# A change to a kernel

A Trainium2 kernel in Tile for eight cores. Each change is traced through the code before it is run; then its result is given, and at the end why.

## The inputs

From the reference program:

~~~python
D_MODEL = 1024
BATCH = 1
SEQ = 1024
DEPTH = 1
DEC_BATCH = 1
DEC_SEQ = 1024
PAST_LEN = 128
GRID_W = 64
GLA_HEADS = 4
GLA_DK = 64
GLA_DV = 128
GLA_KEY = GLA_HEADS * GLA_DK
GLA_VAL = GLA_HEADS * GLA_DV
GLA_RANK = 16
GLA_TAU = 16.0
GLA_CHUNK = 64
POOL_GROUPS = 4
POOL_GC = 64
POOL_WIDTH = POOL_GROUPS * POOL_GC
POOL_WINDOWS = (2, 4, 8, 16)
NA_HEADS = 4
NA_HD = 64
NA_WIDTH = NA_HEADS * NA_HD
NA_WIN_R = 8
NA_WIN_C = 16
N_BRANCH = 3
D_FF = -(-8 * D_MODEL // (3 * 256)) * 256
DEEPNORM_ALPHA = (2 * DEPTH) ** 0.25
DEEPNORM_BETA = (8 * DEPTH) ** -0.25
LN_EPS = 1e-5
RMS_EPS = 1e-6
IN_SIZES = (GLA_KEY, GLA_KEY, GLA_VAL, GLA_VAL, 2 * GLA_RANK, POOL_WIDTH, 3 * NA_WIDTH, N_BRANCH * D_MODEL)
D_IN = sum(IN_SIZES)
IN_OFFSETS = [int(v) for v in np.cumsum(IN_SIZES)[:-1]]
kernel_name = 'hybrid_gla_pool_natten_encoder'
_first_inputs = setup_float32
_narrow_inputs = setup_float32
~~~

The reference program's inputs, by name, type and shape, before any split over the cores:

~~~text
x_prompt: bfloat16 [1, 1024, 1024]
x_sample: bfloat16 [1, 1024, 1024]
w_in: bfloat16 [1, 1024, 5664]
gla_up_f: bfloat16 [1, 16, 256]
gla_up_b: bfloat16 [1, 16, 256]
gla_bias_f: bfloat16 [1, 256]
gla_bias_b: bfloat16 [1, 256]
gla_norm: bfloat16 [1, 128]
pool_w: bfloat16 [1, 4, 64, 64]
pool_scale: bfloat16 [1, 256]
na_rpb: bfloat16 [1, 4, 15, 31]
w_br_a: bfloat16 [1, 512, 1024]
w_br_b: bfloat16 [1, 256, 1024]
w_br_c: bfloat16 [1, 256, 1024]
w_out: bfloat16 [1, 1024, 1024]
ln1_g: bfloat16 [1, 1024]
ln1_b: bfloat16 [1, 1024]
w_gate: bfloat16 [1, 1024, 2816]
w_up: bfloat16 [1, 1024, 2816]
w_down: bfloat16 [1, 2816, 1024]
ln2_g: bfloat16 [1, 1024]
ln2_b: bfloat16 [1, 1024]
~~~

## The kernel

This version passes the check below.

~~~python
import numpy as np
import ml_dtypes
import concourse.bass as bass
import concourse.tile as tile
from concourse import mybir
from concourse.libnrt import PhysicalAddress
from concourse.replica_groups import get_dma_mask_from_physical, logical_to_physical_core_id
BF = mybir.dt.bfloat16
F32 = mybir.dt.float32
U8 = mybir.dt.uint8
AF = mybir.ActivationFunctionType
OP = mybir.AluOpType
ALPHA = 2.0 ** 0.25
NEG = -1.0e30
KB = 1024
GROUPS = [list(range(8))]
def input_shard_spec():
    return {}
def _consts():
    ident = np.eye(128, dtype=np.float32)
    m = np.arange(128)[:, None]
    l = np.arange(128)[None, :]
    same = (m // 64) == (l // 64)
    maskf = (same & (m <= l)).astype(np.uint8)
    maskb = (same & (m >= l)).astype(np.uint8)
    band = np.zeros((4, 128, 5, 128), np.float32)
    for gi, w in enumerate((2, 4, 8, 16)):
        full = np.zeros((1024, 1024), np.float32)
        for t in range(1024):
            lo = max(t - w // 2, 0)
            hi = min(t + w - w // 2, 1024)
            full[lo:hi, t] = 1.0 / (hi - lo)
            full[t, t] -= 1.0
        band[gi, :, 0] = full[0:128, 0:128]
        band[gi, :, 1] = full[128:256, 128:256]
        band[gi, :, 2] = full[896:1024, 896:1024]
        band[gi, :, 3] = full[0:128, 128:256]
        band[gi, :, 4] = full[256:384, 128:256]
    colm = np.full((128, 3, 32), NEG, np.float32)
    rowm = np.full((128, 2, 12), NEG, np.float32)
    starts = (0, 8, 24, 32)
    for p in range(128):
        rq, cq = p // 16, p % 16
        for gt, g in enumerate((0, 1, 3)):
            c = 16 * g + cq
            c0 = min(max(c - 8, 0), 48)
            for ck in range(32):
                ca = starts[g] + ck
                if c0 <= ca < c0 + 16:
                    colm[p, gt, ck] = 0.0
        for half in range(2):
            r = rq + 8 * half
            r0 = min(max(r - 4, 0), 8)
            for rk in range(12):
                ra = rk + 4 * half
                if r0 <= ra < r0 + 8:
                    rowm[p, half, rk] = 0.0
    bf = lambda a: np.ascontiguousarray(a).astype(ml_dtypes.bfloat16)
    return bf(ident), maskf, maskb, bf(band.reshape(4, 128, 640)), bf(colm[::-1].reshape(128, 96)), bf(rowm[::-1].reshape(128, 24)), bf(ident[::-1])
def kernel(tc, ins, outs):
    nc = tc.nc
    pe, act, dve, pool_e, sp = nc.tensor, nc.scalar, nc.vector, nc.gpsimd, nc.sync
    pid = nc.partition_id()
    seq = pid // 4
    hd = pid % 4
    c_ident, c_mf, c_mb, c_band, c_col, c_row, c_flip = _consts()
    d_flip = nc.inline_tensor(c_flip, name="c_flip")
    d_ident = nc.inline_tensor(c_ident, name="c_ident")
    d_mf = nc.inline_tensor(c_mf, name="c_mf")
    d_mb = nc.inline_tensor(c_mb, name="c_mb")
    d_band = nc.inline_tensor(c_band, name="c_band")
    d_col = nc.inline_tensor(c_col, name="c_col")
    d_row = nc.inline_tensor(c_row, name="c_row")
    w_in = ins["w_in"]
    with tc.manual_schedule(engines={mybir.EngineType.SP}), tc.sbuf_pool(name="big", bufs=1) as sb, tc.psum_pool(name="ps", bufs=1) as ps, \
            tc.tile_pool(name="dr", bufs=1, space=bass.MemoryType.DRAM) as dr:
        def T(name, shape, dt, off):
            return sb.tile(shape, dt, name=name, offset=off)
        def PM(name):
            return ps.tile([128, 512], F32, name=name, tag="m", bufs=3)
        def PS(name):
            return ps.tile([128, 512], F32, name=name, tag="s", bufs=2)
        def PG(name):
            return ps.tile([128, 512], F32, name=name, tag="g", bufs=3)
        def PMB(name):
            return ps.tile([128, 1024], BF, name=name, tag="m", bufs=3)
        def PSB(name):
            return ps.tile([128, 1024], BF, name=name, tag="s", bufs=2)
        cur = [0]
        def A(name, shape, dt):
            n = int(np.prod(shape[1:])) * (4 if dt == F32 else 2 if dt == BF else 1)
            n = (n + 31) // 32 * 32
            t = T(name, shape, dt, cur[0])
            cur[0] += n
            return t
        ident = A("ident", [128, 128], BF)
        flip = A("flip", [128, 128], BF)
        ones = A("ones", [128, 128], BF)
        maskf = A("maskf", [128, 128], U8)
        maskb = A("maskb", [128, 128], U8)
        band = A("band", [128, 640], BF)
        upw = A("upw", [128, 128], BF)
        gnormb = A("gnormb", [128, 1], BF)
        gnorm = A("gnorm", [128, 1], F32)
        pscb = A("pscb", [128, 1], BF)
        psc = A("psc", [128, 1], F32)
        poolw = A("poolw", [64, 64], BF)
        epsr = A("epsr", [128, 1], F32)
        mhalf = A("mhalf", [128, 1], F32)
        g1c = A("g1c", [128, 8], F32)
        b1c = A("b1c", [128, 8], F32)
        g1cb = A("g1cb", [128, 8], BF)
        b1cb = A("b1cb", [128, 8], BF)
        small = A("small", [128, 128], F32)
        lnbc = A("lnbc", [128, 4, 1024], BF)
        assert cur[0] <= 14 * KB, cur[0]
        OFF_XO = 14 * KB
        OFF_WB = 22 * KB
        OFF_G = 54 * KB
        OFF_C = 102 * KB
        OFF_W = 117 * KB
        x_own = T("x_own", [128, 2, 1024], BF, OFF_XO)
        xoT = T("xoT", [128, 8, 256], BF, OFF_XO + 4 * KB)
        wbra = T("wbra", [128, 4, 1024], BF, OFF_WB)
        wbn = T("wbn", [128, 4, 1024], BF, OFF_WB + 8 * KB)
        wout = T("wout", [128, 8, 1024], BF, OFF_WB + 16 * KB)
        gw = [T(f"gw{j}", [128, 8, 512], BF, OFF_G + j * 8 * KB) for j in range(6)]
        tg = T("tg", [128, 24, 256], BF, OFF_C)
        xs = [T(f"xs{i}", [128, 1024], BF, OFF_W + i * 2 * KB) for i in range(8)]
        xT = T("xT", [128, 8, 1024], BF, OFF_W + 16 * KB)
        wp = T("wp", [128, 8, 704], BF, OFF_W + 32 * KB)
        M0 = OFF_W + 43 * KB
        M1 = M0 + 9 * KB
        rst = T("rst", [128, 1024], BF, M1 + 12 * KB)
        zt = dr.tile([23, 64], BF, name="zt")
        ez = T("ez", [128, 2, 12, 48], BF, M0)
        tb = T("tb", [128, 2, 3, 384], BF, M0 + 3 * KB)
        colm = T("colm", [128, 3, 32], BF, M0 + 8 * KB)
        rowm = T("rowm", [128, 2, 12], BF, M0 + 8 * KB + 256)
        zero = T("zero", [32, 64], BF, M0 + 8 * KB + 512)
        warm = T("warm", [128, 512], BF, OFF_C + 12 * KB)
        dve.memset(zero[:], 0.0)
        pool_e.dma_start(out=zt[:, :], in_=zero[0:23, :])
        pool_e.dma_start(out=colm[:], in_=d_col[:, :].rearrange("p (g c) -> p g c", g=3))
        pool_e.dma_start(out=rowm[:], in_=d_row[:, :].rearrange("p (g c) -> p g c", g=2))
        pool_e.dma_start(out=zt[4:19, 16:47], in_=ins["na_rpb"][0, bass.ds(hd, 1), :, :].rearrange("a r c -> (a r) c"))
        dve.memset(warm[:], 0.0)
        dve.memset(upw[:], 0.0)
        act.preload_act_table_set("natural_log_exp_and_others")
        pw0 = PS("pw0")
        for z in range(10):
            pe.matmul(pw0[:], lhsT=warm[:, 0:128], rhs=warm[:], start=True, stop=True)
        dve.memset(rst[:], 1.0)
        dve.memset(rst[0:64].rearrange("p (n l) -> p n l", l=64)[:, :, 0:1], 0.0)
        dve.memset(rst[64:128].rearrange("p (n l) -> p n l", l=64)[:, :, 63:64], 0.0)
        col = lambda ap: ap.rearrange("a d -> d a")
        pool_e.memset(mhalf[:], -0.5)
        def ld_wp(dst, base, n):
            src = w_in[0, :, 1536:1568] if base is None else w_in[0, :, bass.ds(hd * n + base, n)]
            sp.dma_start(out=wp[:, :, dst:dst + n], in_=src.rearrange("(k p) c -> p k c", p=128))
        def ld_first(nm):
            for i in range(8):
                if i == 4:
                    ld_wp(320, None, 32)
                    ld_wp(256, 2336, 64)
                sp.dma_start(out=xs[i][:], in_=ins[nm][0, i * 128:(i + 1) * 128, :])
        sp.dma_start(out=ident[:], in_=d_ident[:, :])
        with tc.If(pid < 4) as cmp:
            ld_first("x_prompt")
        with cmp.Else():
            ld_first("x_sample")
        zap = zt[:, :]
        def ld_ez(half, eng):
            for a in range(8):
                src = bass.AP(zap.tensor, zap.offset + (a + (4 if half == 0 else 0)) * 64, [[1, 16], [64, 12], [1, 48]])
                eng.dma_start(out=ez[a * 16:(a + 1) * 16, half], in_=src)
        ld_ez(0, pool_e)
        sp.dma_start(out=upw[64:80, 0:64], in_=ins["gla_up_f"][0, :, bass.ds(hd * 64, 64)])
        sp.dma_start(out=upw[80:96, 64:128], in_=ins["gla_up_b"][0, :, bass.ds(hd * 64, 64)])
        sp.dma_start(out=upw[96:97, 0:64], in_=ins["gla_bias_f"][:, bass.ds(hd * 64, 64)])
        sp.dma_start(out=upw[96:97, 64:128], in_=ins["gla_bias_b"][:, bass.ds(hd * 64, 64)])
        for seg in ((0, 0, 64), (64, 256, 64), (512, 512, 128), (640, 1568, 64), (384, 1824, 64), (448, 2080, 64), (128, 1024, 128)):
            ld_wp(*seg)
        sp.dma_start(out=maskf[:], in_=d_mf[:, :])
        sp.dma_start(out=maskb[:], in_=d_mb[:, :])
        sp.dma_start(out=flip[:], in_=d_flip[:, :])
        sp.dma_start(out=band[:], in_=d_band[bass.ds(hd, 1)].rearrange("a p c -> (a p) c"))
        sp.dma_start(out=poolw[:], in_=ins["pool_w"][0, bass.ds(hd, 1)].rearrange("a p c -> (a p) c"))
        sp.dma_start(out=pscb[0:64, :], in_=col(ins["pool_scale"][:, bass.ds(hd * 64, 64)]))
        sp.dma_start(out=gnormb[:], in_=col(ins["gla_norm"][:, :]))
        for half in range(2):
            for gt in range(3):
                o = tb[:, half, gt].rearrange("p (r c) -> p r c", c=32)
                pool_e.tensor_tensor(out=o, in0=rowm[:, half].unsqueeze(2).to_broadcast([128, 12, 32]),
                                     in1=colm[:, gt].unsqueeze(1).to_broadcast([128, 12, 32]), op=OP.add)
        dve.memset(ones[:], 1.0 / 128.0)
        dve.memset(epsr[:], 1e-6)
        pool_e.tensor_copy(out=gnorm[:], in_=gnormb[:])
        pool_e.tensor_scalar(out=gnorm[:], in0=gnorm[:], scalar1=64.0, scalar2=None, op0=OP.mult)
        pool_e.tensor_copy(out=psc[0:64, :], in_=pscb[0:64, :])
        own = bass.ds(pid * 128, 128)
        sp.dma_start(out=x_own[:, 0, :], in_=ins["x_prompt"][0, own, :])
        sp.dma_start(out=x_own[:, 1, :], in_=ins["x_sample"][0, own, :])
        for j in range(6):
            if j == 2:
                ld_ez(1, sp)
            sp.dma_start(out=gw[j][:], in_=w_in[0, :, 2592 + 512 * j:2592 + 512 * (j + 1)].rearrange("(k p) c -> p k c", p=128))
        sp.dma_start(out=wbra[:], in_=ins["w_br_a"][0].rearrange("(k p) c -> p k c", p=128))
        sp.dma_start(out=wbn[0:64], in_=ins["w_br_b"][0].rearrange("(k p) c -> p k c", p=64))
        sp.dma_start(out=wbn[64:128], in_=ins["w_br_c"][0].rearrange("(k p) c -> p k c", p=64))
        for j, nm in enumerate(("ln1_g", "ln1_b", "ln2_g", "ln2_b")):
            sp.dma_start(out=lnbc[:, j, :], in_=ins[nm][0, :].partition_broadcast(128))
        sp.dma_start(out=g1cb[:], in_=ins["ln1_g"][0, :].rearrange("(k p) -> p k", p=128), allow_slow_non_contiguous=True)
        sp.dma_start(out=b1cb[:], in_=ins["ln1_b"][0, :].rearrange("(k p) -> p k", p=128), allow_slow_non_contiguous=True)
        sp.dma_start(out=wout[:], in_=ins["w_out"][0].rearrange("(k p) c -> p k c", p=128))
        pool_e.tensor_copy(out=g1c[:], in_=g1cb[:])
        pool_e.tensor_copy(out=b1c[:], in_=b1cb[:])
        for half in range(2):
            for gt, j0 in enumerate((16, 8, 0)):
                o = tb[:, half, gt].rearrange("p (r c) -> p r c", c=32)
                pool_e.tensor_tensor(out=o, in0=ez[:, half, :, j0:j0 + 32], in1=o, op=OP.add)
        qq = T("qq", [128, 1024], BF, OFF_W)
        kk = T("kk", [128, 1024], BF, OFF_W + 2 * KB)
        lrT = T("lrT", [128, 1024], BF, OFF_W + 4 * KB)
        sgo = T("sgo", [128, 1024], BF, OFF_W + 6 * KB)
        cqk = T("cqk", [128, 2048], BF, OFF_W + 8 * KB)
        vp = T("vp", [128, 8, 192], BF, OFF_W + 12 * KB)
        cqT = cqk[0:64, 0:1024]
        ckT = cqk[0:64, 1024:2048]
        cvg = cqk[64:128, :].rearrange("p (g r c) -> p g r c", g=4, r=16)
        vt = vp[:, :, 0:128]
        pin = vp[:, :, 128:192]
        starts = (0, 8, 24, 32)
        def proj(c0, m, n):
            pp = (PG if n else PM)(f"pp{c0}_{n}")
            for k in range(8):
                pe.matmul(pp[0:m, :], lhsT=wp[:, k, c0:c0 + m], rhs=xT[:, k, n * 512:(n + 1) * 512], start=(k == 0), stop=(k == 7))
            return pp
        hs = [slice(0, 512), slice(512, 1024)]
        dve.memset(lrT[96:128, :], 1.0)
        la = T("la", [128, 1024], F32, M1)
        t1 = T("t1", [128, 1024], F32, M1 + 4 * KB)
        bcum = T("bcum", [128, 1024], F32, M1 + 8 * KB)
        def x_tr(i):
            pt = PMB(f"ptx{i}")
            for k in range(8):
                pe.transpose(pt[:, k * 128:(k + 1) * 128], xs[i][:, k * 128:(k + 1) * 128], ident[:])
            o = xT[:, :, i * 128:(i + 1) * 128]
            src = pt[:].rearrange("p (k t) -> p k t", k=8)
            if i % 2 == 0:
                dve.tensor_copy(out=o, in_=src)
            else:
                act.copy(out=o, in_=src)
        for n in range(2):
            for i in range(4):
                x_tr(n * 4 + i)
            pp = proj(256, 96, n)
            act.copy(out=lrT[0:96, hs[n]], in_=pp[0:96, :])
        for n in range(2):
            pz = PS(f"pz{n}")
            pe.matmul(pz[:], lhsT=upw[64:128, :], rhs=lrT[64:128, hs[n]], start=True, stop=True)
            act.activation(out=t1[:, hs[n]], in_=pz[:], func=AF.Abs)
            dve.tensor_scalar(out=la[:, hs[n]], in0=pz[:], scalar1=0.0, scalar2=None, op0=OP.min)
            act.activation(out=t1[:, hs[n]], in_=t1[:, hs[n]], func=AF.Exp, scale=-1.0)
            act.activation(out=t1[:, hs[n]], in_=t1[:, hs[n]], func=AF.Ln, bias=1.0)
            dve.tensor_tensor(out=la[:, hs[n]], in0=la[:, hs[n]], in1=t1[:, hs[n]], op=OP.subtract)
            dve.tensor_tensor_scan(out=bcum[0:64, hs[n]], data0=rst[0:64, hs[n]], data1=la[0:64, hs[n]], initial=0.0, op0=OP.mult, op1=OP.add)
            rv_ = slice(n * 512 + 511, n * 512 - 1 if n else None, -1)
            dve.tensor_tensor_scan(out=bcum[64:128, rv_], data0=rst[64:128, rv_], data1=la[64:128, rv_], initial=0.0, op0=OP.mult, op1=OP.add)
        for n in range(2):
            pp = proj(0, 128, n)
            act.activation(out=qq[0:64, hs[n]], in_=pp[0:64, :], func=AF.Copy, scale=0.125)
            dve.tensor_copy(out=kk[0:64, hs[n]], in_=pp[64:128, :])
            act.copy(out=qq[64:128, hs[n]], in_=qq[0:64, hs[n]])
            dve.tensor_copy(out=kk[64:128, hs[n]], in_=kk[0:64, hs[n]])
        for i in range(8):
            pv = (PG if i % 2 else PM)(f"pv{i}")
            for k in range(8):
                pe.matmul(pv[:, 0:192], lhsT=xT[:, k, i * 128:(i + 1) * 128], rhs=wp[:, k, 512:704], start=(k == 0), stop=(k == 7))
            act.copy(out=vp[:, i, :], in_=pv[:, 0:192])
        for n in range(2):
            pp = proj(384, 128, n)
            act.activation(out=cqT[:, hs[n]].rearrange("p (g r c) -> p g r c", g=4, r=8), in_=pp[0:64, :].rearrange("p (r g c) -> p g r c", r=8, g=4), func=AF.Copy, scale=0.125)
            dve.tensor_copy(out=ckT[:, hs[n]], in_=pp[64:128, :])
        for b in range(2):
            pt = ps.tile([128, 1024], BF, name=f"pto{b}", tag="g", bufs=3)
            for k in range(8):
                pe.transpose(pt[:, k * 128:(k + 1) * 128], x_own[:, b, k * 128:(k + 1) * 128], ident[:])
            (act.copy if b else dve.tensor_copy)(out=xoT[:, :, b * 128:(b + 1) * 128], in_=pt[:].rearrange("p (k t) -> p k t", k=8))
        lr3 = lrT[0:64, :].rearrange("p (r c) -> p r c", c=64)
        for g in range(4):
            pool_e.tensor_copy(out=cvg[:, g], in_=lr3[:, :, starts[g]:starts[g] + 32])
        ep = T("ep", [128, 1024], BF, M1 + 4 * KB)
        em = T("em", [128, 1024], BF, M1 + 6 * KB)
        dec = T("dec", [128, 16], F32, M1 + 14 * KB)
        kend = T("kend", [128, 1024], BF, M1 + 0 * KB)
        ket = T("ket", [128, 8, 128], BF, M1 + 2 * KB)
        d1 = T("d1", [128, 128, 16], F32, M1 + 15 * KB)
        d0 = T("d0", [128, 16], F32, M1 + 14 * KB + 64)
        b3 = bcum[:].rearrange("p (n l) -> p n l", l=64)
        act.activation(out=dec[0:64], in_=b3[0:64, :, 63:64].rearrange("p n l -> p (n l)"), func=AF.Exp, scale=1.0 / 16)
        act.activation(out=dec[64:128], in_=b3[64:128, :, 0:1].rearrange("p n l -> p (n l)"), func=AF.Exp, scale=1.0 / 16)
        for n in range(2):
            act.activation(out=em[:, hs[n]], in_=bcum[:, hs[n]], func=AF.Exp, scale=-1.0 / 16)
            dve.tensor_tensor(out=kk[:, hs[n]], in0=kk[:, hs[n]], in1=em[:, hs[n]], op=OP.mult)
            dve.tensor_tensor(out=kend[:, hs[n]].rearrange("p (n l) -> p n l", l=64), in0=kk[:, hs[n]].rearrange("p (n l) -> p n l", l=64),
                              in1=dec[:, n * 8:n * 8 + 8].unsqueeze(2).to_broadcast([128, 8, 64]), op=OP.mult)
            act.activation(out=ep[:, hs[n]], in_=bcum[:, hs[n]], func=AF.Exp, scale=1.0 / 16)
            dve.tensor_tensor(out=qq[:, hs[n]], in0=qq[:, hs[n]], in1=ep[:, hs[n]], op=OP.mult)
        dve.memset(d1[:, :, 0:1], 0.0)
        dve.memset(d0[:, 0:1], 0.0)
        dve.tensor_copy(out=d0[0:64, 1:16], in_=dec[0:64, 0:15])
        dve.tensor_copy(out=d0[64:128, 1:16], in_=dec[64:128, 15:0:-1])
        ssc = T("ssc", [128, 128, 16], BF, M1 + 23 * KB)
        d0b = T("d0b", [128, 128, 16], BF, M1 + 8 * KB)
        pool_e.tensor_copy(out=d0b[:], in_=d0[:].unsqueeze(1).to_broadcast([128, 128, 16]))
        pk = PMB("pk")
        for i in range(8):
            pe.transpose(pk[:, i * 128:(i + 1) * 128], kend[:, i * 128:(i + 1) * 128], ident[:])
        for n in range(2):
            act.copy(out=ket[:, n * 4:n * 4 + 4].rearrange("p a b -> p (a b)"), in_=pk[:, hs[n]])
        for q4 in range(2):
            for par in range(2):
                pd = PM(f"pd{par}{q4}")
                for jj in range(4):
                    n = 2 * (q4 * 4 + jj) + par
                    pe.matmul(pd[:, jj * 128:(jj + 1) * 128], lhsT=ket[64 * par:64 * par + 64, n // 2, :],
                              rhs=vt[64 * par:64 * par + 64, n // 2, :], start=True, stop=True)
                src = pd[:].rearrange("p (n e) -> p e n", n=4)
                n0 = 2 * q4 * 4 + par
                cnt = 4 if n0 + 6 < 15 else 3
                act.copy(out=d1[0:64, :, n0 + 1:n0 + 1 + 2 * cnt - 1:2], in_=src[0:64, :, 0:cnt])
                lo = 1 if n0 == 0 else 0
                hi_slot = 16 - (n0 + 2 * lo)
                m = 4 - lo
                stop = hi_slot - 2 * (m - 1) - 1
                dve.tensor_copy(out=d1[64:128, :, hi_slot:(stop if stop >= 0 else None):-2], in_=src[64:128, :, lo:4])
        tgo = T("tgo", [128, 1024], BF, OFF_C + 12 * KB)
        for n in range(2):
            pp = proj(128, 128, n)
            act.activation(out=tgo[:, hs[n]], in_=pp[:], func=AF.Tanh, scale=0.5)
            dve.scalar_tensor_tensor(out=sgo[:, hs[n]], in0=tgo[:, hs[n]], scalar=1.0, in1=pp[:], op0=OP.add, op1=OP.mult)
        af = T("af", [128, 8, 128], BF, OFF_W + 32 * KB)
        ab = T("ab", [128, 8, 128], BF, OFF_W + 34 * KB)
        pool_e.memset(af[:], 0.0)
        pool_e.memset(ab[:], 0.0)
        dve.tensor_tensor_scan(out=ssc[:].rearrange("p e n -> p (e n)"), data0=d0b[:].rearrange("p e n -> p (e n)"),
                               data1=d1[:].rearrange("p e n -> p (e n)"), initial=0.0, op0=OP.mult, op1=OP.add)
        sst = T("sst", [128, 16, 128], BF, OFF_W + 36 * KB)
        act.copy(out=sst[0:64], in_=ssc[0:64].rearrange("p e n -> p n e"))
        dve.tensor_copy(out=sst[64:128], in_=ssc[64:128, :, ::-1].rearrange("p e n -> p n e"))
        for q4 in range(2):
            pf = PM(f"pf{q4}")
            pb = PM(f"pb{q4}")
            for jj in range(4):
                i = q4 * 4 + jj
                ts_ = slice(i * 128, (i + 1) * 128)
                pe.matmul(pf[:, jj * 128:(jj + 1) * 128], lhsT=kk[0:64, ts_], rhs=qq[0:64, ts_], start=True, stop=True)
                pe.matmul(pb[:, jj * 128:(jj + 1) * 128], lhsT=kk[64:128, ts_], rhs=qq[64:128, ts_], start=True, stop=True)
            dve.copy_predicated(out=af[:, q4 * 4:q4 * 4 + 4, :], mask=maskf[:].unsqueeze(1).to_broadcast([128, 4, 128]),
                                data=pf[:].rearrange("p (a b) -> p a b", a=4))
            dve.copy_predicated(out=ab[:, q4 * 4:q4 * 4 + 4, :], mask=maskb[:].unsqueeze(1).to_broadcast([128, 4, 128]),
                                data=pb[:].rearrange("p (a b) -> p a b", a=4))
        packa = T("packa", [128, 8, 128], BF, OFF_W + 86 * KB)
        packb = T("packb", [128, 8, 128], BF, OFF_W + 88 * KB)
        rs = T("rs", [128, 1024], F32, M1 + 15 * KB)
        dg = T("dg", [128, 8, 128], BF, M1 + 23 * KB)
        osq = T("osq", [128, 1024], BF, M1 + 19 * KB)
        for q4 in range(2):
            p = PM(f"po{q4}")
            for jj in range(4):
                i = q4 * 4 + jj
                sl = slice(jj * 128, (jj + 1) * 128)
                pe.matmul(p[:, sl], lhsT=vt[:, i, :], rhs=af[:, i, :], start=True, stop=False)
                pe.matmul(p[:, sl], lhsT=vt[:, i, :], rhs=ab[:, i, :], start=False, stop=False)
                for c in range(2):
                    n = 2 * i + c
                    pe.matmul(p[:, jj * 128 + c * 64:jj * 128 + (c + 1) * 64], lhsT=sst[:, n, :],
                              rhs=qq[:, n * 64:(n + 1) * 64], start=False, stop=(c == 1))
            act.activation(out=osq[:, hs[q4]], in_=p[:], func=AF.Square)
            pr = PM(f"pr{q4}")
            for jj in range(4):
                i = q4 * 4 + jj
                pe.matmul(pr[:, jj:jj + 1], lhsT=osq[:, i * 128:(i + 1) * 128], rhs=ones[:, 0:1], start=True, stop=True)
            msq = small[:, 64 + q4 * 4:68 + q4 * 4]
            act.activation(out=msq, in_=pr[:, 0:4], func=AF.Identity, bias=epsr[:])
            pool_e.tensor_tensor(out=msq, in0=msq, in1=mhalf[:].to_broadcast([128, 4]), op=OP.pow)
            for jj in range(4):
                dve.tensor_scalar(out=dg[:, q4 * 4 + jj, :], in0=ident[:], scalar1=small[:, 64 + q4 * 4 + jj:65 + q4 * 4 + jj], scalar2=None, op0=OP.mult)
            pe.matmul(pr[:], lhsT=ones[:], rhs=dg[:, q4 * 4:q4 * 4 + 4, :].rearrange("p a b -> p (a b)"), start=True, stop=True)
            dve.scalar_tensor_tensor(out=rs[:, hs[q4]], in0=pr[:], scalar=gnorm[:], in1=sgo[:, hs[q4]], op0=OP.mult, op1=OP.mult)
            dve.tensor_tensor(out=packa[:, q4 * 4:q4 * 4 + 4, :], in0=p[:].rearrange("p (a b) -> p a b", a=4),
                              in1=rs[:, hs[q4]].rearrange("p (a b) -> p a b", a=4), op=OP.mult)
        vn = T("vn", [128, 16, 64], BF, M1 + 12 * KB)
        pvn = PSB("pvn")
        ck3 = ckT.rearrange("p (r c) -> p r c", c=64)
        for g in range(4):
            for rg in range(4):
                pe.transpose(pvn[:, (g * 4 + rg) * 64:(g * 4 + rg + 1) * 64],
                             cvg[:, g, rg * 4:rg * 4 + 4, :].rearrange("p a b -> p (a b)"), ident[64:128, 64:128])
        act.copy(out=vn[:].rearrange("p a b -> p (a b)"), in_=pvn[:])
        nmx = T("nmx", [128, 32], F32, M1 + 14 * KB + 128)
        pr_ = [T(f"P{z}", [128, 384], BF, OFF_W + 28 * KB + z * 768) for z in range(2)]
        pr_ += [T(f"P{z + 2}", [128, 384], BF, OFF_W + 40 * KB + z * 768) for z in range(2)]
        prT = [T(f"PT{z}", [128, 3, 128], BF, OFF_W + 28 * KB + 1536 + z * 768) for z in range(2)]
        prT += [T(f"PT{z + 2}", [128, 3, 128], BF, OFF_W + 40 * KB + 1536 + z * 768) for z in range(2)]
        for half in range(2):
            for g in range(4):
                z = (half * 4 + g)
                gt = (0, 1, 1, 2)[g]
                S = PS(f"S{z}")
                rk0 = 4 * half
                pe.matmul(S[:, 0:384], lhsT=cqT[:, z * 128:(z + 1) * 128],
                          rhs=ck3[:, rk0:rk0 + 12, starts[g]:starts[g] + 32], start=True, stop=False)
                pe.matmul(S[:, 0:384], lhsT=flip[:], rhs=tb[:, half, gt, :], start=False, stop=True)
                mx = nmx[:, z * 2:z * 2 + 1]
                sm = nmx[:, z * 2 + 1:z * 2 + 2]
                dve.tensor_reduce(out=mx, in_=S[:, 0:384], axis=mybir.AxisListType.X, op=OP.max, negate=True)
                P = pr_[z % 4]
                PT = prT[z % 4]
                act.activation(out=P[:], in_=S[:, 0:384], func=AF.Exp, bias=mx, accum_out=sm)
                dve.reciprocal(out=sm, in_=sm)
                dve.tensor_scalar(out=P[:], in0=P[:], scalar1=sm, scalar2=None, op0=OP.mult)
                ptp = S[:].bitcast(BF)
                for c in range(3):
                    pe.transpose(ptp[:, c * 128:(c + 1) * 128], P[:, c * 128:(c + 1) * 128], ident[:])
                dve.tensor_copy(out=PT[:].rearrange("p a b -> p (a b)"), in_=ptp[:, 0:384])
                for c in range(3):
                    pe.matmul(S[64:128, 384:512], lhsT=vn[:, g * 4 + half + c, :], rhs=PT[:, c, :],
                              start=(c == 0), stop=(c == 2))
                o = packb[64:128, half * 4:half * 4 + 4, :].rearrange("p a (r c) -> p (a r) c", r=2)[:, :, g * 16:g * 16 + 16]
                act.copy(out=o, in_=S[64:128, 384:512].rearrange("p (r c) -> p r c", r=8))
        pmT = T("pmT", [64, 1024], BF, M0)
        for q4 in range(2):
            pq = PM(f"pq{q4}")
            for jj in range(4):
                i = q4 * 4 + jj
                srcs = [(i, 0 if i == 0 else 2 if i == 7 else 1)]
                if i > 0:
                    srcs.append((i - 1, 3))
                if i < 7:
                    srcs.append((i + 1, 4))
                for z, (ii, bm) in enumerate(srcs):
                    pe.matmul(pq[0:64, jj * 128:(jj + 1) * 128], lhsT=pin[:, ii, :], rhs=band[:, bm * 128:(bm + 1) * 128],
                              start=(z == 0), stop=(z == len(srcs) - 1))
            act.copy(out=pmT[:, hs[q4]], in_=pq[0:64, :])
            pw = PM(f"pw{q4}")
            pe.matmul(pw[0:64, :], lhsT=poolw[:], rhs=pmT[:, hs[q4]], start=True, stop=True)
            act.activation(out=packb[0:64, q4 * 4:q4 * 4 + 4, :], in_=pw[0:64, :].rearrange("p (a b) -> p a b", a=4),
                           func=AF.Identity, scale=psc[0:64, :])
        recva = T("recva", [128, 8, 128], BF, OFF_W + 82 * KB)
        recvb = T("recvb", [128, 8, 128], BF, OFF_W + 84 * KB)
        for (rc, pk_) in ((recva, packa), (recvb, packb)):
            with tc.collective(replica_groups=GROUPS, shared_outs=[rc[:]], sems=1) as cc:
                (rsem,) = cc.sems
                inc = cc.remote_dma_broadcast_einops(rc[:], pk_[:], remote_sem=rsem, rearrange="R P S F -> S P R F")
                cc.wait_inc(rsem, inc, acquire=[rc[:]])
        for cb2 in range(12):
            pg = PG(f"pg{cb2}")
            for u in range(2):
                cb = cb2 * 2 + u
                for k in range(8):
                    pe.matmul(pg[:, u * 256:(u + 1) * 256], lhsT=gw[cb // 4][:, k, (cb % 4) * 128:(cb % 4 + 1) * 128],
                              rhs=xoT[:, k, :], start=(k == 0), stop=(k == 7))
            act.activation(out=tg[:, cb2 * 2:cb2 * 2 + 2, :].rearrange("p a b -> p (a b)"), in_=pg[:], func=AF.Tanh, scale=0.5)
        wd = []
        for c in range(6):
            wd.append(T(f"wd{c}", [128, 4 if c < 5 else 2, 1024], BF, OFF_G + c * 8 * KB))
        def ld_wd(c):
            n = 4 if c < 5 else 2
            sp.dma_start(out=wd[c][:], in_=ins["w_down"][0, c * 512:c * 512 + n * 128, :].rearrange("(k p) c -> p k c", p=128))
        def ld_gu(c):
            n = 512 if c < 5 else 256
            for (t_, nm) in ((wg[c], "w_gate"), (wu[c], "w_up")):
                sp.dma_start(out=t_[:], in_=ins[nm][0, :, c * 512:c * 512 + n].rearrange("(k p) c -> p k c", p=128))
        for c in range(3):
            ld_wd(c)
        fence = dr.tile([1, 64], BF, name="fence")
        sp.dma_start(out=fence[0:1, 0:32], in_=recva[0:1, 0, 0:32])
        sp.dma_start(out=fence[0:1, 32:64], in_=recvb[0:1, 0, 0:32])
        mT = T("mT", [128, 8, 256], BF, OFF_W + 78 * KB)
        um = [T(f"um{z}", [128, 512], BF, OFF_W + 74 * KB + z * KB) for z in range(4)]
        rva = recva[:].rearrange("p (s h) t -> p h s t", s=2)
        rvb = recvb[:].rearrange("p (s h) t -> p h s t", s=2)
        for d2 in range(4):
            PX = PG if d2 % 2 else PM
            pa, pb_, pc = PX(f"pa{d2}"), PX(f"pbb{d2}"), PX(f"pc{d2}")
            for u in range(2):
                d = d2 * 2 + u
                dsl = slice(d * 128, (d + 1) * 128)
                for h in range(4):
                    pe.matmul(pa[:, u * 256:(u + 1) * 256], lhsT=wbra[:, h, dsl], rhs=rva[:, h], start=(h == 0), stop=(h == 3))
                for h in range(4):
                    pe.matmul(pb_[:, u * 256:(u + 1) * 256], lhsT=wbn[0:64, h, dsl], rhs=rvb[0:64, h], start=(h == 0), stop=(h == 3))
                    pe.matmul(pc[:, u * 256:(u + 1) * 256], lhsT=wbn[64:128, h, dsl], rhs=rvb[64:128, h], start=(h == 0), stop=(h == 3))
            tgs = lambda br: tg[:, br * 8 + d2 * 2:br * 8 + d2 * 2 + 2, :].rearrange("p a b -> p (a b)")
            ua, ub = um[(d2 % 2) * 2], um[(d2 % 2) * 2 + 1]
            md = mT[:, d2 * 2:d2 * 2 + 2, :].rearrange("p a b -> p (a b)")
            dve.scalar_tensor_tensor(out=ua[:], in0=tgs(0), scalar=1.0, in1=pa[:], op0=OP.add, op1=OP.mult)
            dve.scalar_tensor_tensor(out=ub[:], in0=tgs(1), scalar=1.0, in1=pb_[:], op0=OP.add, op1=OP.mult)
            dve.scalar_tensor_tensor(out=md, in0=tgs(2), scalar=1.0, in1=pc[:], op0=OP.add, op1=OP.mult)
            ea = dve if d2 == 3 else pool_e
            ea.tensor_tensor(out=ua[:], in0=ua[:], in1=ub[:], op=OP.add)
            ea.tensor_tensor(out=md, in0=ua[:], in1=md, op=OP.add)
        wg, wu = [], []
        off = OFF_W
        for c in range(6):
            n = 512 if c < 5 else 256
            wg.append(T(f"wg{c}", [128, 8, n], BF, off))
            wu.append(T(f"wu{c}", [128, 8, n], BF, off + n * 16))
            off += n * 32
        hT = [T(f"hT{b}", [128, 22, 128], BF, OFF_C + b * 5632) for b in range(2)]
        x1T = [T(f"x1T{b}", [128, 8, 128], BF, OFF_C + 11264 + b * 2048) for b in range(2)]
        every = [[T(f"every{b}{n}", [128, 8, 512], BF, (OFF_W if b else OFF_WB) + n * 8 * KB) for n in range(2)] for b in range(2)]
        xh = [T(f"xh{b}", [128, 1024], BF, OFF_XO + 4 * KB + b * 2 * KB) for b in range(2)]
        mv = small
        pows = []
        epi = []
        def ln_stats(tin, base, eps):
            for n in range(2):
                dve.bn_stats(out=mv[:, base + n * 6:base + n * 6 + 6], in_=tin[:, n * 512:(n + 1) * 512])
            dve.bn_aggr(out=mv[:, base + 12:base + 14], in_=mv[:, base:base + 12])
            epi.append(dve.tensor_scalar(out=mv[:, base + 14:base + 15], in0=mv[:, base + 13:base + 14], scalar1=eps, scalar2=None, op0=OP.add))
            pows.append(pool_e.tensor_tensor(out=mv[:, base + 15:base + 16], in0=mv[:, base + 14:base + 15], in1=mhalf[:], op=OP.pow))
            return mv[:, base + 12:base + 13], mv[:, base + 15:base + 16]
        tln = [T(f"tln{b}", [128, 1024], F32, OFF_WB + 24 * KB + b * 4 * KB) for b in range(2)]
        x1 = [T(f"x1_{b}", [128, 1024], F32, OFF_WB + 16 * KB + b * 4 * KB) for b in range(2)]
        tl0 = [T(f"tl0_{b}", [128, 1024], F32, OFF_W + 66 * KB + b * 4 * KB) for b in range(2)]
        xev = []
        def mk_x1T(b):
            for hf in range(2):
                px = (PMB if hf else PSB)(f"px{b}{hf}")
                for kk_ in range(4):
                    k = hf * 4 + kk_
                    pe.transpose(px[:, kk_ * 128:(kk_ + 1) * 128], xh[b][:, k * 128:(k + 1) * 128], ident[:])
                for kk_ in range(4):
                    k = hf * 4 + kk_
                    src = px[:, kk_ * 128:(kk_ + 1) * 128]
                    if hf:
                        act.activation(out=x1T[b][:, k, :], in_=src, func=AF.Identity, scale=g1c[:, k:k + 1], bias=b1c[:, k:k + 1])
                    else:
                        xev.append(dve.tensor_scalar(out=x1T[b][:, k, :], in0=src, scalar1=g1c[:, k:k + 1], scalar2=b1c[:, k:k + 1], op0=OP.mult, op1=OP.add))
        pws = {}
        for b in range(2):
            for n in range(2):
                pw = pws[b, n] = (PM if b else PG)(f"pwo{b}{n}")
                for k in range(8):
                    pe.matmul(pw[:], lhsT=mT[:, k, b * 128:(b + 1) * 128], rhs=wout[:, k, n * 512:(n + 1) * 512], start=(k == 0), stop=(k == 7))
        def ln1(b):
            for n in range(2):
                pw = pws[b, n]
                dve.scalar_tensor_tensor(out=tl0[b][:, n * 512:(n + 1) * 512], in0=x_own[:, b, n * 512:(n + 1) * 512], scalar=2 * ALPHA, in1=pw[:], op0=OP.mult, op1=OP.add)
            mu, rstd = ln_stats(tl0[b], b * 16, 4e-5)
            dve.tensor_scalar(out=xh[b][:], in0=tl0[b][:], scalar1=mu, scalar2=rstd, op0=OP.subtract, op1=OP.mult)
        ln1(0)
        mk_x1T(0)
        with tc.issue_after(xev[3].ins):
            ln1(1)
        for c in range(6):
            ld_gu(c)
        for c in range(3, 6):
            ld_wd(c)
        with tc.issue_after(pows[1].ins):
            for b in range(2):
                pool_e.tensor_tensor(out=x1[b][:], in0=xh[b][:], in1=lnbc[:, 0, :], op=OP.mult)
                pool_e.tensor_tensor(out=x1[b][:], in0=x1[b][:], in1=lnbc[:, 1, :], op=OP.add)
        sil = [T(f"sil{z}", [128, 512], BF, OFF_XO + z * KB) for z in range(4)]
        yb = [T(f"yb{b}", [128, 1024], BF, OFF_XO + 4 * KB + b * 2 * KB) for b in range(2)]
        for b in range(2):
            for f4 in range(6):
                nb = 4 if f4 < 5 else 2
                if b == 0 and f4 == 2:
                    mk_x1T(1)
                pg, pu = PG(f"fg{b}{f4}"), PM(f"fu{b}{f4}")
                for u in range(nb):
                    f = f4 * 4 + u
                    fs = slice(f * 128, (f + 1) * 128)
                    for k in range(8):
                        pe.matmul(pg[:, u * 128:(u + 1) * 128], lhsT=wg[f4][:, k, u * 128:(u + 1) * 128], rhs=x1T[b][:, k, :], start=(k == 0), stop=(k == 7))
                    for k in range(8):
                        pe.matmul(pu[:, u * 128:(u + 1) * 128], lhsT=wu[f4][:, k, u * 128:(u + 1) * 128], rhs=x1T[b][:, k, :], start=(k == 0), stop=(k == 7))
                s_ = sil[f4 % 4]
                w = nb * 128
                act.activation(out=s_[:, 0:w], in_=pg[:, 0:w], func=AF.Silu)
                dve.tensor_tensor(out=hT[b][:, f4 * 4:f4 * 4 + nb, :].rearrange("p a b -> p (a b)"), in0=s_[:, 0:w], in1=pu[:, 0:w], op=OP.mult)
            pys = [PS(f"py{b}0"), PS(f"py{b}1"), PM(f"py{b}2")]
            base = 32 + b * 40
            nst = 0
            for z, (n, c0, w) in enumerate(((0, 0, 512), (1, 0, 256), (1, 256, 256))):
                py = pys[z]
                gs = slice(n * 512 + c0, n * 512 + c0 + w)
                for f in range(22):
                    pe.matmul(py[:, 0:w], lhsT=hT[b][:, f, :], rhs=wd[f // 4][:, f % 4, gs], start=(f == 0), stop=(f == 21))
                dve.scalar_tensor_tensor(out=tln[b][:, gs], in0=x1[b][:, gs], scalar=ALPHA, in1=py[:, 0:w], op0=OP.mult, op1=OP.add)
                for q in range(w // 256):
                    qs = slice(gs.start + q * 256, gs.start + q * 256 + 256)
                    dve.bn_stats(out=mv[:, base + nst * 6:base + nst * 6 + 6], in_=tln[b][:, qs])
                    nst += 1
            dve.bn_aggr(out=mv[:, base + 24:base + 26], in_=mv[:, base:base + 24])
            mu, rstd = mv[:, base + 24:base + 25], mv[:, base + 27:base + 28]
            dve.tensor_scalar(out=mv[:, base + 26:base + 27], in0=mv[:, base + 25:base + 26], scalar1=1e-5, scalar2=None, op0=OP.add)
            pool_e.tensor_tensor(out=rstd, in0=mv[:, base + 26:base + 27], in1=mhalf[:], op=OP.pow)
            def ln2(n):
                cs = slice(n * 512, (n + 1) * 512)
                dve.scalar_tensor_tensor(out=tln[b][:, cs], in0=tln[b][:, cs], scalar=mu, in1=lnbc[:, 2, cs], op0=OP.subtract, op1=OP.mult)
                return dve.scalar_tensor_tensor(out=yb[b][:, cs], in0=tln[b][:, cs], scalar=rstd, in1=lnbc[:, 3, cs], op0=OP.mult, op1=OP.add)
            first = ln2(0)
            with tc.issue_after(first.ins):
                ln2(1)
            with tc.collective(replica_groups=GROUPS, shared_outs=[every[b][0][:], every[b][1][:]], sems=2) as cc:
                if b == 0:
                    incs = [cc.remote_dma_broadcast_einops(every[b][n][:], yb[b][:, n * 512:(n + 1) * 512], remote_sem=cc.sems[n],
                                                           repeat="R p f -> S p R f") for n in range(2)]
                    for n in range(2):
                        cc.wait_inc(cc.sems[n], incs[n], acquire=[every[b][n][:]])
                for arm in (tc.SwitchCoreId([mybir.EngineType.Pool]) if b else ()):
                    rank = arm.logical % 8
                    phys = [logical_to_physical_core_id(arm.logical - rank + r, arm.node_id_4) for r in range(8)]
                    masks = [get_dma_mask_from_physical(p, phys[0]) for p in phys]
                    to = PhysicalAddress.from_phys(phys[0])
                    for n in range(2):
                        cc.remote_dma(every[b][n][:, rank, :], yb[b][:, n * 512:(n + 1) * 512], remote_sem=cc.sems[n],
                                      pid=to.pnc, routing_id=to.rid, dma_engine_mask=masks[rank])
                    if rank == 0:
                        for n in range(2):
                            cc.wait_inc(cc.sems[n], sum(m.bit_count() for m in masks), acquire=[every[b][n][:]])
            for n in range(2):
                sp.dma_start(out=outs[b][0][:, n * 512:(n + 1) * 512].rearrange("(r p) f -> p r f", r=8), in_=every[b][n][:], cond=(pid == 0))
~~~

## The check

Each version is built for the chip and then run in the instruction-level simulator with its race detector on. The run must end, and the outputs must be finite and agree with the reference within bounds. A version can fail by a data race, a semaphore race, a deadlock, NaN or inf, wrong values, a read of memory that it has not written, or a refusal by the build. The simulator fills memory that was never written with NaN and refuses most reads of bytes that still belong to an earlier tile. Tile gives a tile its slot at its first write; tiles of one tag take their slots in the order in which the code first writes them, while other ready work may be reordered; a deadlock over slots is found when the kernel is built.

## Change 1, to the kernel above

~~~diff
--- before.py
+++ after.py
@@ -278,6 +278,49 @@
             for k in range(8):
                 pe.matmul(pv[:, 0:192], lhsT=xT[:, k, i * 128:(i + 1) * 128], rhs=wp[:, k, 512:704], start=(k == 0), stop=(k == 7))
             act.copy(out=vp[:, i, :], in_=pv[:, 0:192])
+        ep = T("ep", [128, 1024], BF, M1 + 4 * KB)
+        em = T("em", [128, 1024], BF, M1 + 6 * KB)
+        dec = T("dec", [128, 16], F32, M1 + 14 * KB)
+        kend = T("kend", [128, 1024], BF, M1 + 0 * KB)
+        ket = T("ket", [128, 8, 128], BF, M1 + 2 * KB)
+        st = T("st", [128, 16, 128], F32, M1 + 15 * KB)
+        d0 = T("d0", [128, 16], F32, M1 + 14 * KB + 64)
+        b3 = bcum[:].rearrange("p (n l) -> p n l", l=64)
+        act.activation(out=dec[0:64], in_=b3[0:64, :, 63:64].rearrange("p n l -> p (n l)"), func=AF.Exp, scale=1.0 / 16)
+        act.activation(out=dec[64:128], in_=b3[64:128, :, 0:1].rearrange("p n l -> p (n l)"), func=AF.Exp, scale=1.0 / 16)
+        for n in range(2):
+            act.activation(out=em[:, hs[n]], in_=bcum[:, hs[n]], func=AF.Exp, scale=-1.0 / 16)
+            dve.tensor_tensor(out=kk[:, hs[n]], in0=kk[:, hs[n]], in1=em[:, hs[n]], op=OP.mult)
+            dve.tensor_tensor(out=kend[:, hs[n]].rearrange("p (n l) -> p n l", l=64), in0=kk[:, hs[n]].rearrange("p (n l) -> p n l", l=64),
+                              in1=dec[:, n * 8:n * 8 + 8].unsqueeze(2).to_broadcast([128, 8, 64]), op=OP.mult)
+            act.activation(out=ep[:, hs[n]], in_=bcum[:, hs[n]], func=AF.Exp, scale=1.0 / 16)
+            dve.tensor_tensor(out=qq[:, hs[n]], in0=qq[:, hs[n]], in1=ep[:, hs[n]], op=OP.mult)
+        dve.tensor_copy(out=d0[0:64, :], in_=dec[0:64, :])
+        dve.tensor_copy(out=d0[64:128, :], in_=dec[64:128, ::-1])
+        sst = T("sst", [128, 16, 128], BF, M1 + 23 * KB)
+        pool_e.memset(sst[0:64, 0, :], 0.0)
+        pool_e.memset(sst[64:128, 15, :], 0.0)
+        pk = PMB("pk")
+        for i in range(8):
+            pe.transpose(pk[:, i * 128:(i + 1) * 128], kend[:, i * 128:(i + 1) * 128], ident[:])
+        for n in (0, 1):
+            (dve.tensor_copy if n else act.copy)(out=ket[:, n * 4:n * 4 + 4].rearrange("p a b -> p (a b)"), in_=pk[:, hs[n]])
+        for q in range(4):
+            pd = PM(f"pd{q}")
+            for jj in range(4 if q < 3 else 3):
+                for rows, n in ((slice(0, 64), q * 4 + jj), (slice(64, 128), 15 - q * 4 - jj)):
+                    kr = slice(64 * (n % 2), 64 * (n % 2) + 64)
+                    pe.matmul(pd[rows, jj * 128:(jj + 1) * 128], lhsT=ket[kr, n // 2, rows], rhs=vt[kr, n // 2, :], start=True, stop=True)
+            for jj in range(4 if q < 3 else 3):
+                m = q * 4 + jj
+                if m == 0:
+                    dve.tensor_copy(out=st[:, 1, :], in_=pd[:, 0:128])
+                else:
+                    dve.scalar_tensor_tensor(out=st[:, m + 1, :], in0=st[:, m, :], scalar=d0[:, m:m + 1], in1=pd[:, jj * 128:(jj + 1) * 128],
+                                             op0=OP.mult, op1=OP.add)
+            a, b = q * 4 + 1, min(q * 4 + 5, 16)
+            act.copy(out=sst[0:64, a:b, :], in_=st[0:64, a:b, :])
+            pool_e.tensor_copy(out=sst[64:128, 16 - b:16 - a, :], in_=st[64:128, b - 1:a - 1:-1, :])
         for n in range(2):
             pp = proj(384, 128, n)
             act.activation(out=cqT[:, hs[n]].rearrange("p (g r c) -> p g r c", g=4, r=8), in_=pp[0:64, :].rearrange("p (r g c) -> p g r c", r=8, g=4), func=AF.Copy, scale=0.125)
@@ -290,51 +333,6 @@
         lr3 = lrT[0:64, :].rearrange("p (r c) -> p r c", c=64)
         for g in range(4):
             pool_e.tensor_copy(out=cvg[:, g], in_=lr3[:, :, starts[g]:starts[g] + 32])
-        ep = T("ep", [128, 1024], BF, M1 + 4 * KB)
-        em = T("em", [128, 1024], BF, M1 + 6 * KB)
-        dec = T("dec", [128, 16], F32, M1 + 14 * KB)
-        kend = T("kend", [128, 1024], BF, M1 + 0 * KB)
-        ket = T("ket", [128, 8, 128], BF, M1 + 2 * KB)
-        d1 = T("d1", [128, 128, 16], F32, M1 + 15 * KB)
-        d0 = T("d0", [128, 16], F32, M1 + 14 * KB + 64)
-        b3 = bcum[:].rearrange("p (n l) -> p n l", l=64)
-        act.activation(out=dec[0:64], in_=b3[0:64, :, 63:64].rearrange("p n l -> p (n l)"), func=AF.Exp, scale=1.0 / 16)
-        act.activation(out=dec[64:128], in_=b3[64:128, :, 0:1].rearrange("p n l -> p (n l)"), func=AF.Exp, scale=1.0 / 16)
-        for n in range(2):
-            act.activation(out=em[:, hs[n]], in_=bcum[:, hs[n]], func=AF.Exp, scale=-1.0 / 16)
-            dve.tensor_tensor(out=kk[:, hs[n]], in0=kk[:, hs[n]], in1=em[:, hs[n]], op=OP.mult)
-            dve.tensor_tensor(out=kend[:, hs[n]].rearrange("p (n l) -> p n l", l=64), in0=kk[:, hs[n]].rearrange("p (n l) -> p n l", l=64),
-                              in1=dec[:, n * 8:n * 8 + 8].unsqueeze(2).to_broadcast([128, 8, 64]), op=OP.mult)
-            act.activation(out=ep[:, hs[n]], in_=bcum[:, hs[n]], func=AF.Exp, scale=1.0 / 16)
-            dve.tensor_tensor(out=qq[:, hs[n]], in0=qq[:, hs[n]], in1=ep[:, hs[n]], op=OP.mult)
-        dve.memset(d1[:, :, 0:1], 0.0)
-        dve.memset(d0[:, 0:1], 0.0)
-        dve.tensor_copy(out=d0[0:64, 1:16], in_=dec[0:64, 0:15])
-        dve.tensor_copy(out=d0[64:128, 1:16], in_=dec[64:128, 15:0:-1])
-        ssc = T("ssc", [128, 128, 16], BF, M1 + 23 * KB)
-        d0b = T("d0b", [128, 128, 16], BF, M1 + 8 * KB)
-        pool_e.tensor_copy(out=d0b[:], in_=d0[:].unsqueeze(1).to_broadcast([128, 128, 16]))
-        pk = PMB("pk")
-        for i in range(8):
-            pe.transpose(pk[:, i * 128:(i + 1) * 128], kend[:, i * 128:(i + 1) * 128], ident[:])
-        for n in range(2):
-            act.copy(out=ket[:, n * 4:n * 4 + 4].rearrange("p a b -> p (a b)"), in_=pk[:, hs[n]])
-        for q4 in range(2):
-            for par in range(2):
-                pd = PM(f"pd{par}{q4}")
-                for jj in range(4):
-                    n = 2 * (q4 * 4 + jj) + par
-                    pe.matmul(pd[:, jj * 128:(jj + 1) * 128], lhsT=ket[64 * par:64 * par + 64, n // 2, :],
-                              rhs=vt[64 * par:64 * par + 64, n // 2, :], start=True, stop=True)
-                src = pd[:].rearrange("p (n e) -> p e n", n=4)
-                n0 = 2 * q4 * 4 + par
-                cnt = 4 if n0 + 6 < 15 else 3
-                act.copy(out=d1[0:64, :, n0 + 1:n0 + 1 + 2 * cnt - 1:2], in_=src[0:64, :, 0:cnt])
-                lo = 1 if n0 == 0 else 0
-                hi_slot = 16 - (n0 + 2 * lo)
-                m = 4 - lo
-                stop = hi_slot - 2 * (m - 1) - 1
-                dve.tensor_copy(out=d1[64:128, :, hi_slot:(stop if stop >= 0 else None):-2], in_=src[64:128, :, lo:4])
         tgo = T("tgo", [128, 1024], BF, OFF_C + 12 * KB)
         for n in range(2):
             pp = proj(128, 128, n)
@@ -344,11 +342,6 @@
         ab = T("ab", [128, 8, 128], BF, OFF_W + 34 * KB)
         pool_e.memset(af[:], 0.0)
         pool_e.memset(ab[:], 0.0)
-        dve.tensor_tensor_scan(out=ssc[:].rearrange("p e n -> p (e n)"), data0=d0b[:].rearrange("p e n -> p (e n)"),
-                               data1=d1[:].rearrange("p e n -> p (e n)"), initial=0.0, op0=OP.mult, op1=OP.add)
-        sst = T("sst", [128, 16, 128], BF, OFF_W + 36 * KB)
-        act.copy(out=sst[0:64], in_=ssc[0:64].rearrange("p e n -> p n e"))
-        dve.tensor_copy(out=sst[64:128], in_=ssc[64:128, :, ::-1].rearrange("p e n -> p n e"))
         for q4 in range(2):
             pf = PM(f"pf{q4}")
             pb = PM(f"pb{q4}")
@@ -364,7 +357,7 @@
         packa = T("packa", [128, 8, 128], BF, OFF_W + 86 * KB)
         packb = T("packb", [128, 8, 128], BF, OFF_W + 88 * KB)
         rs = T("rs", [128, 1024], F32, M1 + 15 * KB)
-        dg = T("dg", [128, 8, 128], BF, M1 + 23 * KB)
+        dg = T("dg", [128, 8, 128], BF, M1 + 8 * KB)
         osq = T("osq", [128, 1024], BF, M1 + 19 * KB)
         for q4 in range(2):
             p = PM(f"po{q4}")
@@ -400,10 +393,8 @@
                              cvg[:, g, rg * 4:rg * 4 + 4, :].rearrange("p a b -> p (a b)"), ident[64:128, 64:128])
         act.copy(out=vn[:].rearrange("p a b -> p (a b)"), in_=pvn[:])
         nmx = T("nmx", [128, 32], F32, M1 + 14 * KB + 128)
-        pr_ = [T(f"P{z}", [128, 384], BF, OFF_W + 28 * KB + z * 768) for z in range(2)]
-        pr_ += [T(f"P{z + 2}", [128, 384], BF, OFF_W + 40 * KB + z * 768) for z in range(2)]
-        prT = [T(f"PT{z}", [128, 3, 128], BF, OFF_W + 28 * KB + 1536 + z * 768) for z in range(2)]
-        prT += [T(f"PT{z + 2}", [128, 3, 128], BF, OFF_W + 40 * KB + 1536 + z * 768) for z in range(2)]
+        pr_ = [T(f"P{z}", [128, 384], BF, M1 + 4 * KB + z * 768) for z in range(4)]
+        prT = [T(f"PT{z}", [128, 3, 128], BF, o_) for z, o_ in enumerate((M1 + 7 * KB, M1 + 10 * KB, M1 + 10 * KB + 768, OFF_W + 40 * KB))]
         for half in range(2):
             for g in range(4):
                 z = (half * 4 + g)
~~~

### Trace

1. The diff, in order.
- Hunk 1 adds the decay and state block after the `vp` loop: `ep`, `em`, `dec`, `kend`, `ket` at their old offsets, `st` (F32, 8 KiB, M1+15K), `d0`, `sst` at M1+23K, `pk`, four `pd{q}` banks on tag "m", and a stepwise recurrence on VectorE.
- Hunk 2 removes the old block: `d1`, `ssc`, `d0b`, and four `pd{par}{q4}` banks, one per parity.
- Hunk 3 removes the scan and the old `sst` at OFF_W+36K.
- Hunk 4 moves `dg` to M1+8K.
- Hunk 5 moves `P*` and `PT*` to M1+4K, M1+7K, M1+10K and OFF_W+40K.

2. Recurrence. The old scan gave state[n] = dec[n-1]·state[n-1] + kv[n-1] for the forward half. The new line computes `st[:, m + 1, :]` from `st[:, m, :]`, `d0[:, m:m + 1]` and `pd` block jj, with `d0[0:64]` = dec. For m=0, slot 1 = kv[0]. For m=1, slot 2 = dec[1]·slot 1 + kv[1]. For m=14 (q=3, jj=2), slot 15 = dec[14]·slot 14 + kv[14]. The forward half agrees. For the backward half, n = 15 - m and `d0[64:128, m]` = dec[15-m], so slot m+1 is the state entering chunk 14-m. It agrees too.

3. Is any slot of `st` or `sst` read unwritten? Slot 0 of `st` is never written, but m=0 takes the `tensor_copy` branch and later reads start at slot 1. For q=0, a=1 and b=5: forward `sst` 1..4, backward `sst` 11..14 from `st[4:0:-1]`, that is slots 4,3,2,1. Slot 4 goes to index 11 = 15-4, which is right. For q=3, a=13 and b=16: forward 13..15, backward 0..2 from slots 15,14,13. The two memsets give `sst[0:64, 0]` and `sst[64:128, 15]`. All 16 indices of both halves are covered before `lhsT=sst[:, n, :]`.

4. Offsets within M1.
- `kend` 0-2K and `ket` 2-4K lie on `la`, which the scans have read; `ep` 4-6K and `em` 6-8K lie on `t1`, whose last reader is the subtraction.
- `dg` 8-10K and two PT tiles 10K to 11.5K lie on `bcum` (8-12K), last read by the exps.
- `P0..P3` take 4K to 7K and `PT0` 7K to 7.75K, on dead `ep` and `em`.
- `nmx` starts at 14K+128, after `dec` and `d0`, which end exactly there.
- `PT3` at OFF_W+40K lies in the tail of `wp`, last read by `proj(128, ...)`.
- `rs` 15-19K and `osq` 19-21K come after the copies out of `st`; `sst` at 23-27K is no longer shared with `dg`.
Tile tracks these overlaps as dependencies, and no reader of the old contents follows a new writer in the code.

5. Operands. The `scalar_tensor_tensor` has one PSUM tensor (`pd`) and one SBUF tensor (`st`), plus an SBUF `[128,1]` scalar, which is legal for VectorE. The `pool_e.tensor_copy` moves SBUF to SBUF only. Each matmul has 64 contraction rows, 64 output partitions and 128 columns, and the operand starts are 0 or 64. Nothing here is refused by a printed rule.

6. Tag "m" order: `pk`, then `pd0` to `pd3`, three slots. `pd0` is released by its VectorE reads, and those need only `d0` and earlier `st` slots. The fourth allocation waits on readers that wait on nothing later, so no cycle forms.

7. Accumulation flags. Every `pd` matmul has start and stop set, so each overwrites its own 128 columns. A cleared bit elsewhere in the bank loses no data, since no second matmul adds to a block. This closes.

8. Which row tile writes which bank? `kr = slice(64 * (n % 2), ...)` picks the row tile by the parity of n, and `rows` picks the column tile. Run q=0 in `pd0`:
- jj=0: forward n=0, row tile 0, partitions 0-63, columns 0-127; backward n=15, row tile 64, partitions 64-127, the same columns.
- jj=1: forward n=1, row tile 64, partitions 0-63, columns 128-255; backward n=14, row tile 0, partitions 64-127.
- jj=2: forward n=2, row tile 0; backward n=13, row tile 64.
So one 2 KiB bank receives writes from both row tiles, and even the same quadrants (partitions 0-63) receive row tile 0 at jj=0 and row tile 64 at jj=1. The last bank, q=3, does the same with n=12, 3, 13, 2, 14, 1.

9. Does anything order those writes? All are on TensorE, with disjoint output columns and no instruction of another engine between them, so no semaphore wait falls between them. The Trainium skill's PSUM page says that different row tiles cannot access the same PSUM bank at the same time and that software must ensure synchronisation. It measures a collision error for two TensorE writes from different row tiles into one bank and quadrant. Queue order is no help: the skill's TensorE page says matmuls in distinct row groups run concurrently, with starts about 4 ns apart. Tile gives two TensorE instructions queue order only, which does not suffice across row tiles.

10. The removed block is a contrast. `pd{par}{q4}` held a single `par` for all four jj, so each bank saw only row tile 64·par. The neighbouring `pf`/`pb` pair and the later `pb_`/`pc` pair likewise put each row half in its own bank. In the new loop, could the separation survive because the intervening matmul delays the next? The forward matmul at jj=1 uses subarray rows 64-127 and columns 0-63, and the jj=0 forward one uses rows 0-63 and columns 0-63. The subarrays are disjoint, and the printed lines hold no wait that lets the first finish. The suspicion stands.

11. Weighing. The arithmetic, coverage, offsets, operand rules and slot order close. One fault remains: `pd{q}` mixes row tiles 0 and 64 in one bank with no ordering, in every trip of q and on every schedule that keeps code order. The forecast is a PSUM bank conflict found at the first `pd0` matmuls, ahead of any comparison of values.

Verdict before the run: it fails with a data race (chance of passing: 13 in 100).

### Result

The version failed with a data race.

~~~text
concourse.bass_interp.WorkerRaceCondition: Worker process crashed during simulation: 1 (exit code 1), 2 (exit code 1), 3 (exit code 1), 4 (exit code 1), 5 (exit code 1), 6 (exit code 1), 7 (exit code 1), 8 (exit code 1)
Worker 1 raised bass_rust.PsumBankConflict: PSUM bank conflict (core 0): PE WRITE(pd0_546) and the earlier PE WRITE(pd0_546) both use PSUM bank 3, partitions 0-31, and nothing orders them: the earlier instruction is PE instruction #370 and engine PE is only synchronized with PE instructions through #360. PSUM collision: two Tensor Engine matmuls from different row tiles (stationary operands at SBUF partitions 0 and 64, tiling mode 64x64) write the same PSUM bank quadrant (partitions 0-63 and 0-63) without ordering. The PE array runs different row tiles of one tiling mode concurrently; on trn2  [cut]
Prior Instruction I-547 :  PE Matmult out=[dt.float32@pd0_546_set:[[512, 64], [1, 128]]] in=[dt.bfloat16@vp_282_set:[[1536, 64], [1, 128]], dt.bfloat16@ket_515_set:[[1024, 64], [1, 64]]] start_tensor_calc=True stop_tensor_calc=True tile_size=(64, 64) tile_position=(0, 0) ldweights=False  layer=timed_kernel
Current Instruction I-549 :  PE Matmult out=[dt.float32@pd0_546_set+128:[[512, 64], [1, 128]]] in=[dt.bfloat16@vp_282_set+98304:[[1536, 64], [1, 128]], dt.bfloat16@ket_515_set+65536:[[1024, 64], [1, 64]]] start_tensor_calc=True stop_tensor_calc=True tile_size=(64, 64) tile_position=(64, 0) ldweights=False  layer=timed_kernel
Prior Instruction Traceback:
File "kernel.py", line 313, in kernel
pe.matmul(pd[rows, jj * 128:(jj + 1) * 128], lhsT=ket[kr, n // 2, rows], rhs=vt[kr, n // 2, :], start=True, stop=True)
~~~

## Trying a fix

Step 8 found it. `I-547` at `tile_position=(0, 0)` and `I-549` at `(64, 0)` are `pd0`'s forward writes for n=0 and n=1, in bank 3. Here each row tile gets its own bank; forward and backward parities differ, so each half then reads its own bank.

~~~diff
--- before.py
+++ after.py
@@ -307,16 +307,17 @@
             (dve.tensor_copy if n else act.copy)(out=ket[:, n * 4:n * 4 + 4].rearrange("p a b -> p (a b)"), in_=pk[:, hs[n]])
         for q in range(4):
-            pd = PM(f"pd{q}")
+            pd = [PM(f"pd{par}{q}") for par in range(2)]
             for jj in range(4 if q < 3 else 3):
                 for rows, n in ((slice(0, 64), q * 4 + jj), (slice(64, 128), 15 - q * 4 - jj)):
                     kr = slice(64 * (n % 2), 64 * (n % 2) + 64)
-                    pe.matmul(pd[rows, jj * 128:(jj + 1) * 128], lhsT=ket[kr, n // 2, rows], rhs=vt[kr, n // 2, :], start=True, stop=True)
+                    pe.matmul(pd[n % 2][rows, jj * 128:(jj + 1) * 128], lhsT=ket[kr, n // 2, rows], rhs=vt[kr, n // 2, :], start=True, stop=True)
             for jj in range(4 if q < 3 else 3):
                 m = q * 4 + jj
-                if m == 0:
-                    dve.tensor_copy(out=st[:, 1, :], in_=pd[:, 0:128])
-                else:
-                    dve.scalar_tensor_tensor(out=st[:, m + 1, :], in0=st[:, m, :], scalar=d0[:, m:m + 1], in1=pd[:, jj * 128:(jj + 1) * 128],
-                                             op0=OP.mult, op1=OP.add)
+                for rows, par in ((slice(0, 64), m % 2), (slice(64, 128), 1 - m % 2)):
+                    if m == 0:
+                        dve.tensor_copy(out=st[rows, 1, :], in_=pd[par][rows, 0:128])
+                    else:
+                        dve.scalar_tensor_tensor(out=st[rows, m + 1, :], in0=st[rows, m, :], scalar=d0[rows, m:m + 1],
+                                                 in1=pd[par][rows, jj * 128:(jj + 1) * 128], op0=OP.mult, op1=OP.add)
             a, b = q * 4 + 1, min(q * 4 + 5, 16)
             act.copy(out=sst[0:64, a:b, :], in_=st[0:64, a:b, :])
~~~

Each bank now receives one parity of n, hence one row tile. The halves read parities m % 2 and 1 - m % 2, matching n=m and n=15-m. Eight banks pass through tag "m" with three slots; each pair is first written in creation order, and its readers need no later bank, so no slot cycle forms. `st`, `sst` and the offsets keep their coverage. The remaining risk is a fault later in the run that the early stop hid. Chance of passing: 88 in 100.

The patched version passed the check.

The run confirms that the patch cures the fault: each `pd{par}{q}` bank now takes one row tile, so no conflicting pair is left. It also bears out the values and the slot order, though the patched version was not run on a chip. The patch gives up the single 128-partition VectorE update per step, which becomes two of 64 partitions, and uses two tag "m" tiles per trip in place of one.

## Why change 1 failed

The rule stands on the Trainium skill's PSUM page: TensorE writes from different row tiles of one tiling mode into one bank and quadrant need an ordering, and disjoint columns do not replace it. Before the change, each `pd{par}{q4}` held chunks of one parity, so one row half fed each bank.

The failing version is at risk on the chip as well: for such writes the page measured error 1004 at four or more fp32 columns, and here there are 128.

The trace in hindsight. The forecast was right, and steps 8 and 9 decided it.

Step 1 is loose in "four `pd{par}{q4}` banks, one per parity": the four tiles are two per parity. Step 4 is false in "`sst` at 23-27K is no longer shared with `dg`": the old `sst` lay at OFF_W+36K, and it was `ssc` that shared M1+23K with `dg`. Step 9 is false in "no semaphore wait falls between them": the matmul for n=0 reads `ket` block 0, from the ScalarE copy, and the one for n=15 reads block 7, so it waits for VectorE's copy. That wait is on VectorE and does not order the write for n=0 before the one for n=1. None of these touches the finding.

The result settles the doubt in step 10 whether the intervening matmul orders the pair: it does not.

To carry over. When matmuls whose operands take only some of the 128 rows are regrouped into shared PSUM banks, list for each bank and quadrant the start partition of every stationary operand. Two different row tiles of one tiling mode there need an ordering, even with disjoint columns.
